# A change to a kernel

A Trainium2 kernel in Tile. Each change is traced through the code before it is run; then its result is given, and at the end why.

## The inputs

From the reference program:

~~~python
D_MODEL = 2048
BATCH = 1
SEQ = 256
DEPTH = 1
N_MIXERS = 3
N_HEADS = 16
HEAD_DIM = D_MODEL // N_HEADS
D_FF = 4 * D_MODEL
CONV_WIDTH = 31
MOBA_BLOCK = 256
MOBA_TOPK = 3
MOBA_Q_CHUNK = 16
FOX_Q_BLOCK = 128
NORM_EPS = 1e-6
NEG_INF = -1e30
LAYER_MIXERS = tuple(i % N_MIXERS for i in range(DEPTH))
N_CONV = LAYER_MIXERS.count(0)
N_MOBA = LAYER_MIXERS.count(1)
N_FOX = LAYER_MIXERS.count(2)
HEAD_DIM_2 = 128
N_HEADS_A = D_MODEL // 256
N_KV_A = max(1, N_HEADS_A // 4)
N_HEADS_B = D_MODEL // 256
GRID_W = 64
NA_ROWS = 8
NA_COLS = 16
Q_BLOCK = 128
ROPE_THETA = 10000.0
ROPE_AXIS_DIM = HEAD_DIM_2 // 2
D_FF_2 = -(-(8 * D_MODEL) // (3 * 256)) * 256
IN_SPLITS = (
    N_HEADS_A * HEAD_DIM_2,
    N_KV_A * HEAD_DIM_2,
    N_KV_A * HEAD_DIM_2,
    N_HEADS_B * HEAD_DIM_2,
    N_HEADS_B * HEAD_DIM_2,
    N_HEADS_B * HEAD_DIM_2,
    D_MODEL,
    D_MODEL,
)
D_IN = sum(IN_SPLITS)
_drawn_inputs = setup_inputs
def setup_inputs(seed=0):
    out = dict(first_inputs(seed))
    for name, value in second_inputs(seed + 1).items():
        if name != "x":
            out[name + "_2"] = value
    return out
def setup_inputs(seed=0):
    import zlib
    import numpy as np
    out = dict(_drawn_inputs(seed))
    spreads = {}
    factors = {'norm1_g': 4.596,
     'norm2_g': 3.33,
     'conv_b_in': 4.764,
     'conv_ln_g': 4.229,
     'conv_ln_b': 4.739,
     'conv_b_out': 2.927,
     'b_ada_2': 5.749,
     'norm1_w_2': 8.0,
     'q_norm_w_2': 8.0,
     'k_norm_w_2': 8.0,
     'nat_rpb_2': 51.242,
     'norm2_w_2': 6.909,
     'conv_dw_b': 3.667}
    for name, (base, spread) in spreads.items():
        noise = np.random.default_rng([zlib.crc32(name.encode()), seed]).standard_normal(out[name].shape)
        drawn = base * np.exp(spread * noise) if base else spread * noise
        out[name] = jnp.asarray(drawn.astype(out[name].dtype))
    for name, factor in factors.items():
        out[name] = (out[name] * factor).astype(out[name].dtype)
    return out
~~~

## The kernel

This version passes the check below. Parts that the changes do not touch are left out, as marked.

~~~python
import math
from contextlib import ExitStack, contextmanager
import numpy as np
import concourse.bass as bass
import concourse.tile as tile
from concourse import mybir
F32 = mybir.dt.float32
F32R = mybir.dt.float32r
AF = mybir.ActivationFunctionType
ALU = mybir.AluOpType
AX = mybir.AxisListType
P = 128
D = 2048
KB = D // P
S = 256
HD = 128
GRID_W = 64
NA_ROWS = 8
NA_COLS = 16
CONV_W = 31
D_FF = 8192
D_FF2 = 5632
EPS = 1e-6
SCALE = HD ** -0.5
FF_GROUPS = (16, 14, 14)
AHEAD = 1
CONV_PACE = 1.1
LN_STEPS = 6
WOUT_PACE = 1.2
MLP_PACE = 0.64
MERGE_PACE = 1.5
FFN_PACE = 0.18
QKV_PACE = 0.3
EARLY = 6
SLICES = 8
NATIVE = (8, 11, 14)
PE_CONV = (4, 10, 14, 15)
POOL_CONV = (1, 3, 5, 7, 9, 12)
NPROD = 8
NU = 7
PAD = 4
TAPS = 8
POOL_TAPS = 8
LAG = 2
RING = 6
QKV_ORDER = [8, 9, 10, 11, *range(8)] + [b + i for i in range(8) for b in (12, 20, 28)]
_VEC = [
    ("c", 16), ("c_2", 16), ("norm1_g", 16), ("norm2_g", 16), ("mod_b", 96),
    ("conv_b_in", 32), ("conv_dw_b", 16), ("conv_ln_g", 16), ("conv_ln_b", 16),
    ("conv_b_out", 16), ("norm1_w_2", 16), ("norm2_w_2", 16), ("b_ada_2", 96),
    ("final_w_2", 16), ("q_norm_w_2", 1), ("k_norm_w_2", 1), ("conv_dw_w", 16 * CONV_W),
    ("conv_pe_w", 32 * len(PE_CONV)),
]
VOFF = {}
# ... lines 55 to 58 left out
NVEC = _o
C_ID, C_COS, C_SIN, C_ROT, C_FLIP, C_MASK, C_REP, NCONST = 0, 128, 384, 640, 768, 896, 960, 992
class Builder:
    def __init__(self, ctx, tc, a):
        self.tc, self.nc, self.a = tc, tc.nc, a
        pool = lambda n, b, **k: ctx.enter_context(tc.tile_pool(name=n, bufs=b, **k))
        self.big = pool("big", 1)
        self.wp = pool("wp", 4)
        self.sp = pool("sp", 4)
        self.tp = pool("tp", 8)
        self.ps = pool("ps", 5, space=bass.MemoryType.PSUM)
        self.n = 0
        self.jobs = []
        self.rate = self.due = 0.0
        self.stages = []
        self.between = None
        self.plan, self.ahead = self.weights(), []
    @contextmanager
    def in_order(self):
        block = self.nc.cur_bb.bb.instructions
        n = len(block)
        yield
        last = {}
        for i in block[n:]:
            if i.engine in last:
                self.tc.add_manual_dep(
                    i, last[i.engine],
                    mybir.DependencyInfo(mybir.DependencyClass.NoSync, mybir.DependencyReason.DATA),
                    reason="in_order")
            last[i.engine] = i.name
    def nm(self, s):
        self.n += 1
        return f"{s}_{self.n}"
    def t1(self, w=S):
        return self.tp.tile([P, w], F32, tag="t1", name=self.nm("t1"))
    def t2(self):
        return self.tp.tile([P, 2, S], F32, tag="t2", bufs=2, name=self.nm("t2"))
    def small(self, w=16):
        return self.tp.tile([P, w], F32, tag="sm", bufs=4, name=self.nm("sm"))
    def keep(self, shape, name):
        return self.big.tile(shape, F32, tag=name, name=name)
    def mmps(self):
        return self.ps.tile([P, 2 * S], F32, tag="mm", name=self.nm("mm"))
    def aux(self):
        return self.ps.tile([P, 2 * S], F32, tag="aux", bufs=3, name=self.nm("aux"))
    def vec(self, name, i=0, n=1):
        o = VOFF[name] + i
        return self.vecs[:, o:o + n]
    def split(self, hi, lo, src):
        self.nc.scalar.copy(hi, src)
        self.nc.vector.tensor_tensor(out=lo, in0=src, in1=hi, op=ALU.subtract)
    def weights(self):
        a = self.a
        out = []
        for j in range(EARLY, 16):
            out += [(a["conv_in"][16 + j], 16, j not in NATIVE), (a["conv_in"][j], 16)]
        out += [(a["conv_out"][j], 16) for j in range(16)]
        for g in range(4):
            out += [(a["w1"][g * 16 + j], 16) for j in range(16)]
            out += [(a["w2"][j][:, g * D:(g + 1) * D], 16) for j in range(16)]
        out += [(a["win"][b], 16) for b in QKV_ORDER]
        out += [(a["win"][b], 16) for b in (36, 52)]
        for j in range(16):
            if j < 15:
                out += [(a["win"][b + j + 1], 16) for b in (36, 52)]
            out.append((a["oab"][j], 16))
        out += [(a["wout"][j], 16) for j in range(16)]
        f0 = 0
        for n in FF_GROUPS:
            out += [((a["wg"] if j % 2 == 0 else a["wu"])[f0 + j // 2], 16) for j in range(2 * n)]
            out += [(a["wd"][j][:, f0 * P:(f0 + n) * P], n) for j in range(16)]
            f0 += n
        return out
    def take(self):
        while self.plan and len(self.ahead) <= AHEAD:
            self.ahead.append(self.load_w(*self.plan.pop(0)))
        return self.ahead.pop(0)
    def load_w(self, src, nk=16, parted=True):
        w = self.wp.tile([P, nk, P], F32, tag="wf", name=self.nm("wf"))
        self.nc.sync.dma_start(out=w, in_=src.rearrange("p (k c) -> p k c", c=P))
        if not parted:
            return w
        parts = []
        for k0 in range(0, nk, 8):
            n = min(8, nk - k0)
            wh = self.sp.tile([P, n, P], F32R, tag="wh", name=self.nm("wh"))
            wl = self.sp.tile([P, n, P], F32R, tag="wl", name=self.nm("wl"))
            self.nc.scalar.copy(wh, w[:, k0:k0 + n, :])
            if self.between:
                self.between()
            self.nc.vector.tensor_tensor(out=wl, in0=w[:, k0:k0 + n, :], in1=wh, op=ALU.subtract)
            parts.append((wh, wl))
        return parts
    def mm(self, ps, w, k, x, first, last):
        wh, wl = w[k // 8]
        h, l = wh[:, k % 8, :], wl[:, k % 8, :]
        for i, (a, b) in enumerate(((h, 0), (h, 1), (l, 0))):
            self.nc.tensor.matmul(ps, lhsT=a, rhs=x[:, b], start=(first and i == 0), stop=(last and i == 2))
    def mm_group(self, ws, x, ks, xs=None):
        xs = xs or ks
        pss = [self.mmps()[:, :S] for _ in ws]
        for i, (k, kx) in enumerate(zip(ks, xs)):
            for ps, w in zip(pss, ws):
                self.mm(ps, w, k, x[:, kx], i == 0, i == len(ks) - 1)
        return pss
    def linear(self, n, x, nk, evict, step=None, lead=3):
        j = 0
        while j < n:
            g = lead if j == 0 else 1
            g = min(g, n - j)
            ws = [self.take() for i in range(g)]
            pss = self.mm_group(ws, x, list(range(nk)))
            for i in range(g):
                evict(j + i, pss[i])
                if step:
                    step()
            j += g
    def mod_part(self, src, part, cvec, bias, out):
        nc = self.nc
        H = D // 2
        red = self.small()
        for half in range(2):
            acc = self.wp.tile([P, H], F32, tag="acc", bufs=1, name=self.nm("acc"))
            c0 = part * D + half * H
            for k in range(0, KB, 2):
                w = self.wp.tile([P, 2, H], F32, tag="wf", name=self.nm("wm"))
                nc.sync.dma_start(out=w, in_=src[k * P:(k + 2) * P, c0:c0 + H].rearrange("(k p) c -> p k c", p=P))
                for i in range(2):
                    if k + i == 0:
                        nc.vector.tensor_scalar_mul(acc, w[:, 0], cvec[:, 0:1])
                    else:
                        nc.vector.scalar_tensor_tensor(out=acc, in0=w[:, i], scalar=cvec[:, k + i:k + i + 1], in1=acc,
                                                       op0=ALU.mult, op1=ALU.add)
                yield
            for g in range(2):
                tr = self.aux()
                for j in range(4):
                    nc.tensor.transpose(tr[:, j * P:(j + 1) * P], acc[:, (4 * g + j) * P:(4 * g + j + 1) * P],
                                        self.ident)
                nc.vector.tensor_reduce(out=red[:, 8 * half + 4 * g:8 * half + 4 * g + 4],
                                        in_=tr.rearrange("p (j k) -> p j k", k=P), op=ALU.add, axis=AX.X)
        nc.vector.tensor_add(out=out, in0=red, in1=bias)
        yield
    def mod_part_pe(self, src, part, cpad, bias, out):
        nc = self.nc
        row = self.aux()
        for k in range(KB):
            w = self.wp.tile([P, D], F32, tag="wf", name=self.nm("wm"))
            nc.sync.dma_start(out=w, in_=src[k * P:(k + 1) * P, part * D:(part + 1) * D])
            for j in range(4):
                nc.tensor.matmul(row[32 * j:32 * j + 32, :], lhsT=cpad[:, k], rhs=w[:, j * 512:(j + 1) * 512],
                                 start=(k == 0), stop=(k == KB - 1), skip_group_check=True)
            yield
        rows = self.t2().rearrange("p a t -> p (a t)")
        nc.scalar.copy(rows, row)
        tr = self.aux()
        for b in range(4):
            nc.tensor.transpose(tr[:, b * P:(b + 1) * P], rows[:, b * P:(b + 1) * P], self.ident)
        nc.vector.tensor_tensor(out=out.rearrange("p (j b) -> p j b", j=4),
                                in0=tr.rearrange("p (b j c) -> p j b c", b=4, j=4)[:, :, :, 0],
                                in1=bias.rearrange("p (j b) -> p j b", j=4), op=ALU.add)
        yield
    def run(self, gen):
        for _ in gen:
            pass
    def pace(self, rate, wait=0):
        self.rate, self.due = rate, -wait * rate
    def step(self, n=None):
        self.due += self.rate if n is None else n
        while self.due >= 1 and self.jobs:
            self.due -= 1
            while self.jobs:
                try:
                    next(self.jobs[0])
                    break
                except StopIteration:
                    self.jobs.pop(0)
        if not self.jobs:
            self.due = 0.0
    def flush(self):
        while self.jobs:
            self.step(1)
    def advance(self):
        for g in list(self.stages):
            try:
                next(g)
            except StopIteration:
                self.stages.remove(g)
    def rstd(self, ps, out=None):
        nc = self.nc
        v, y, t = self.t1(), self.t1(), self.t1()
        nc.scalar.activation(y, ps, AF.Abs_reciprocal_sqrt, bias=self.eps)
        nc.vector.tensor_scalar_add(v, ps, EPS)
        nc.vector.tensor_tensor(out=t, in0=y, in1=y, op=ALU.mult)
        nc.vector.scalar_tensor_tensor(out=t, in0=t, scalar=-0.5, in1=v, op0=ALU.mult, op1=ALU.mult)
        r = self.t1() if out is None else out
        nc.vector.scalar_tensor_tensor(out=r, in0=t, scalar=1.5, in1=y, op0=ALU.add, op1=ALU.mult)
        return r
    def warm_rsqrt(self, src):
        d = self.small(1)
        self.nc.scalar.activation(d, src, AF.Abs_reciprocal_sqrt, scale=0.0, bias=self.eps)
    def square_sum(self, ps, src, j):
        nc = self.nc
        if j == 0:
            self.sqs = self.tp.tile([P, S], F32, tag="sqs", bufs=1, name=self.nm("sqs"))
            nc.scalar.activation(self.sqs, src, AF.Square)
            return
        sq = self.t1()
        nc.scalar.activation(sq, src, AF.Square)
        if j < KB - 1:
            nc.vector.tensor_tensor(out=self.sqs, in0=self.sqs, in1=sq, op=ALU.add)
        if j == KB - 2:
            nc.tensor.matmul(ps, lhsT=self.ones_d, rhs=self.sqs, start=True, stop=False)
        if j == KB - 1:
            nc.tensor.matmul(ps, lhsT=self.ones_d, rhs=sq, start=False, stop=True)
    def sq_into(self, ps, src, first, last, ones=None):
        sq = self.t1()
        self.nc.scalar.activation(sq, src, AF.Square)
        self.nc.tensor.matmul(ps, lhsT=self.ones_d if ones is None else ones, rhs=sq, start=first, stop=last)
    def norm_to(self, dst, ps, a, b):
        nc = self.nc
        r = self.rstd(ps)
        for kb in range(KB):
            h = self.t1()
            nc.vector.scalar_tensor_tensor(out=h, in0=self.x[:, kb], scalar=a[:, kb:kb + 1], in1=r,
                                           op0=ALU.mult, op1=ALU.mult)
            nc.scalar.activation(dst[:, kb, 0], h, AF.Identity, bias=b[:, kb:kb + 1])
            nc.vector.scalar_tensor_tensor(out=dst[:, kb, 1], in0=h, scalar=b[:, kb:kb + 1], in1=dst[:, kb, 0],
                                           op0=ALU.add, op1=ALU.subtract)
    def gain(self, name, sc, g):
        t = self.keep([P, 16], name)
        self.nc.vector.scalar_tensor_tensor(out=t, in0=sc, scalar=1.0, in1=g, op0=ALU.add, op1=ALU.mult)
        return t
    def actHL(self, tag):
        t = self.big.tile([P, KB * 2 * S + 64], F32R, tag=tag, name=self.nm(tag))
        return t[:, 4:4 + KB * 2 * S].rearrange("p (k a t) -> p k a t", a=2, t=S)
    def head_norm_rope(self, q, w):
        nc = self.nc
        ps = self.aux()
        self.sq_into(ps[:, :S], q, True, True, ones=self.ones_h)
        r = self.rstd(ps[:, :S])
        nc.vector.scalar_tensor_tensor(out=q, in0=q, scalar=w, in1=r, op0=ALU.mult, op1=ALU.mult)
        yield
        yield
        rot = self.aux()
        nc.tensor.matmul(rot[:, :S], lhsT=self.rot, rhs=q, start=True, stop=True)
        ta, tb = self.t1(), self.t1()
        nc.vector.tensor_tensor(out=ta, in0=q, in1=self.cos, op=ALU.mult)
        nc.vector.tensor_tensor(out=tb, in0=rot[:, :S], in1=self.sin, op=ALU.mult)
        nc.vector.tensor_tensor(out=q, in0=ta, in1=tb, op=ALU.add)
    def tokens_first(self, v, out):
        nc = self.nc
        tr = self.aux()
        for kb in range(2):
            nc.tensor.transpose(tr[:, kb * P:(kb + 1) * P], v[:, kb * P:(kb + 1) * P], self.ident)
        nc.scalar.copy(out, tr[:, :S])
    def attend(self, q, k, v, dst, bias=None):
        nc = self.nc
        sc = self.aux()
        for b in range(2):
            nc.tensor.matmul(sc[:, b * S:(b + 1) * S], lhsT=q[:, b * P:(b + 1) * P], rhs=k,
                             start=(b == 0), stop=(b == 1), skip_group_check=True)
        p = self.t2()
        m, l = self.small(2), self.small(2)
        if bias is None:
            src = sc.rearrange("p (b k) -> p b k", b=2)
            scale = SCALE
        else:
            src = p
            scale = 1.0
            for b in range(2):
                nc.vector.scalar_tensor_tensor(out=p[:, b], in0=sc[:, b * S:(b + 1) * S], scalar=SCALE, in1=bias[b],
                                               op0=ALU.mult, op1=ALU.add)
        nc.vector.tensor_reduce(out=m, in_=src, op=ALU.max, axis=AX.X)
        nc.vector.tensor_scalar_mul(m, m, -scale)
        for b in range(2):
# ... lines 335 to 342 left out
        for kb in range(2):
# ... lines 344 to 349 left out
        for kb in range(2):
            nc.tensor.matmul(o[:, :S], lhsT=v[:, kb * P:(kb + 1) * P], rhs=pt[:, kb], start=(kb == 0), stop=(kb == 1))
        self.split(dst[:, 0], dst[:, 1], o[:, :S])
    def build(self):
# ... lines 354 to 369 left out
        self.eps = self.keep([P, 1], "eps")
        nc.vector.memset(self.eps, EPS)
        self.ones_h = self.keep([P, P], "ones_h")
# ... lines 373 to 376 left out
        mod = lambda b, i: mods[:, b * 96 + i * 16:b * 96 + (i + 1) * 16]
# ... lines 378 to 384 left out
        def mod_job_pe(i):
            return self.mod_part_pe(a["mod_w"], i - 2, cpad, self.vec("mod_b", i * 16, 16), mod(0, i))
        def mod_job(b, i):
            return self.mod_part(a["mod_w"] if b == 0 else a["w_ada"], i if b else i - 2, sc[:, b * 16:(b + 1) * 16],
                                 self.vec("mod_b" if b == 0 else "b_ada_2", i * 16, 16), mod(b, i))
        SH1, SC1, G1, SH2, SC2, G2 = range(6)
        front = self.big.tile([P, 2 * KB * S], F32, tag="uHL", name="front")
# ... lines 392 to 394 left out
        slots = self.big.tile([P, 4, D], F32, tag="m", name="slots")
        ring = [slots[:, n] for n in range(4)]
        ring += [front[:, KB * S + n * D:KB * S + (n + 1) * D] for n in range(RING - 4)]
        KS = KB // SLICES
        W = KS * P
        def load_mod(n):
            if n < 4 * SLICES:
                nc.sync.dma_start(out=ring[n % RING], in_=a["mod_a"][n // 4, n % 4])
        def load_early(s):
            out = []
            for c0, n in ((0, 8), (8, 4)):
                w = self.wp.tile([P, n * W], F32, tag="wf", name=self.nm("we"))
                nc.sync.dma_start(out=w, in_=a["cin0"][s][:, c0 * W:(c0 + n) * W])
                out += [w[:, q * W:(q + 4) * W] for q in range(0, n, 4)]
            return out
        def mod_slice(s):
            row = self.aux()
            for g in range(4):
                for i in range(4):
                    nc.tensor.matmul(row[32 * i:32 * i + 32, :], lhsT=cpad[:, 4 * g + i],
                                     rhs=ring[(4 * s + g) % RING][:, i * 512:(i + 1) * 512], start=(g == 0),
                                     stop=(g == 3), skip_group_check=True)
                load_mod(4 * s + g + RING)
            rows = self.t2().rearrange("p a t -> p (a t)")
            nc.scalar.copy(rows, row)
            return rows
        def scaled(s):
            for kb in range(s * KS, (s + 1) * KS):
                nc.vector.tensor_tensor(out=xn[:, kb], in0=x[:, kb], in1=r, op=ALU.mult)
        def h_slice(s, rows):
            tr = self.aux()
            for b in range(4):
                nc.tensor.matmul(tr[:, b:b + 1], lhsT=rows[:, b * P:(b + 1) * P], rhs=sel, start=(b == 0),
                                 stop=(b == 3), skip_group_check=True)
            k0 = s * KS
            scl, shf, av = mod(0, SC1)[:, k0:k0 + KS], mod(0, SH1)[:, k0:k0 + KS], a1[:, k0:k0 + KS]
            nc.vector.tensor_tensor(out=scl, in0=tr[:, :KS], in1=self.vec("mod_b", SC1 * 16 + k0, KS), op=ALU.add)
            nc.vector.scalar_tensor_tensor(out=av, in0=scl, scalar=1.0, in1=self.vec("norm1_g", k0, KS),
                                           op0=ALU.add, op1=ALU.mult)
            nc.vector.tensor_tensor(out=shf, in0=tr[:, KS:2 * KS], in1=self.vec("mod_b", SH1 * 16 + k0, KS),
                                    op=ALU.add)
            for kb in range(k0, k0 + KS):
                nc.scalar.activation(xn[:, kb], xn[:, kb], AF.Identity, scale=a1[:, kb:kb + 1],
                                     bias=mod(0, SH1)[:, kb:kb + 1])
                self.split(h[:, kb, 0], h[:, kb, 1], xn[:, kb])
        def split_early(w):
            wh = self.sp.tile([P, 4, KS, P], F32R, tag="wh", name=self.nm("wh"))
            wl = self.sp.tile([P, 4, KS, P], F32R, tag="wl", name=self.nm("wl"))
            self.split(wh.rearrange("p c k n -> p (c k n)"), wl.rearrange("p c k n -> p (c k n)"), w)
            return wh, wl
        def early(s, q, part, cs=range(4)):
            wh, wl = part
            for c in cs:
                i, half = divmod(4 * q + c, 2)
                dst = pairs[i][:, half * S:(half + 1) * S]
                for kk in range(KS):
                    k = s * KS + kk
                    for n, (w, b) in enumerate(((wh, 0), (wh, 1), (wl, 0))):
                        nc.tensor.matmul(dst, lhsT=w[:, c, kk], rhs=h[:, k, b],
                                         start=(k == 0 and n == 0 and half == 0),
                                         stop=(k == KB - 1 and n == 2 and half == 1), skip_group_check=True)
        pairs = [self.mmps() for i in range(EARLY - 1)] + [self.aux()]
        for n in range(4):
            load_mod(n)
        we = load_early(0)
        nc.sync.dma_start(out=const[:, :late_c], in_=a["const"][:, :late_c])
        we1 = load_early(1)
        for n in range(4, RING):
            load_mod(n)
        st = self.aux()
        for kb in range(KB):
            self.square_sum(st[:, :S], x[:, kb], kb)
        r = self.rstd(st[:, :S], out=self.tp.tile([P, S], F32, tag="rs", bufs=1, name="rs"))
        scaled(0)
        rows = mod_slice(0)
        parts = [split_early(we[0])]
        h_slice(0, rows)
        parts += [split_early(we[1]), split_early(we[2])]
        scaled(1)
        wait = []
        queues = {"dve": [], "pool": [], "pe": []}
        live = {}
        clock = [0]
        late, summed = [], []
        def into_mean(now):
            for due, i in [t for t in late if t[0] <= now]:
                late.remove((due, i))
                nc.tensor.matmul(mean[:, :S], lhsT=self.ones_d, rhs=co[:, i], start=not summed,
                                 stop=(len(summed) == KB - 1))
                summed.append(i)
        def tap(i, j):
            return self.vec("conv_dw_w", i * CONV_W + j)
        def done(i):
            late.append((clock[0] + LAG, i))
            del live[i % NU]
        def conv_pe(i, u):
            n = PE_CONV.index(i)
            wd, rep = wdiag[:, n % 2], reps[:, n % 2]
            wt = self.vec("conv_pe_w", 32 * n, 32)
            nc.vector.tensor_tensor(out=wd.rearrange("p (g c) -> p g c", c=32),
                                    in0=const[:, C_REP:C_REP + 32].unsqueeze(1).to_broadcast([P, 32, 32]),
                                    in1=wt.unsqueeze(2).to_broadcast([P, 32, 32]), op=ALU.mult)
            yield
            for gg in range(0, 4, 2):
                ps = self.mmps()
                for g in (gg, gg + 1):
                    for j in range(4):
                        nc.tensor.matmul(ps[32 * j:32 * j + 32, (g - gg) * S:(g - gg + 1) * S],
                                         lhsT=self.ident[:, 32 * g:32 * g + 32], rhs=u[:, PAD - j:PAD - j + S],
                                         start=(g == gg), stop=(g == gg + 1), skip_group_check=True)
                nc.scalar.copy(rep[:, gg * S:(gg + 2) * S], ps)
            yield
            acc = self.mmps()
            for q in range(8):
                for g in range(4):
                    w = wd[:, (8 * g + q) * 32:(8 * g + q + 1) * 32]
                    nc.tensor.matmul(acc[32 * g:32 * g + 32, 4 * q:S], lhsT=w,
                                     rhs=rep[:, g * S:(g + 1) * S - 4 * q], start=(q == 0), stop=(q == 7),
                                     skip_group_check=True)
            nc.scalar.activation(co[:, i], acc[:, :S], AF.Identity, bias=self.vec("conv_dw_b", i))
            done(i)
            yield
        def conv_pool(i, u):
            dst = co[:, i]
            nc.scalar.activation(dst, u[:, PAD:], AF.Identity, scale=tap(i, CONV_W - 1),
                                 bias=self.vec("conv_dw_b", i))
            for j in range(CONV_W - 2, -1, -1):
                s = CONV_W - 1 - j
                pr = prods[:, j % NPROD, :S - s]
                nc.scalar.activation(pr, u[:, PAD:PAD + S - s], AF.Identity, scale=tap(i, j))
                nc.gpsimd.tensor_tensor(out=dst[:, s:], in0=dst[:, s:], in1=pr, op=ALU.add)
                if j == 0:
                    done(i)
                yield
        def conv_dve(i, u):
            acc = self.mmps()[:, :S]
            nc.vector.tensor_scalar_mul(acc, u[:, PAD:], tap(i, CONV_W - 1))
            for j in range(CONV_W - 2, -1, -1):
                s = CONV_W - 1 - j
                nc.vector.scalar_tensor_tensor(out=acc[:, s:], in0=u[:, PAD:PAD + S - s], scalar=tap(i, j),
                                               in1=acc[:, s:], op0=ALU.mult, op1=ALU.add)
                if j == 0:
                    nc.scalar.activation(co[:, i], acc, AF.Identity, bias=self.vec("conv_dw_b", i))
                    done(i)
                yield
        def taps(**n):
            for name, count in n.items():
                q = queues[name]
                while q and count:
                    try:
                        next(q[0])
                        count -= 1
                    except StopIteration:
                        q.pop(0)
        def glu(i, a_ps, sg):
            while i % NU in live:
                taps(**{live[i % NU]: 1})
            u = us[:, i % NU]
            nc.vector.scalar_tensor_tensor(out=u[:, PAD:], in0=a_ps, scalar=self.vec("conv_b_in", i), in1=sg,
                                           op0=ALU.add, op1=ALU.mult)
            kind = "pe" if i in PE_CONV else "pool" if i in POOL_CONV else "dve"
            live[i % NU] = kind
            queues[kind].append({"pe": conv_pe, "pool": conv_pool, "dve": conv_dve}[kind](i, u))
        def early_glu(i):
            sg = self.t1()
            nc.scalar.activation(sg, pairs[i][:, :S], AF.Sigmoid, bias=self.vec("conv_b_in", i + 16))
            glu(i, pairs[i][:, S:], sg)
        for s in range(SLICES):
# ... lines 563 to 580 left out
            else:
                room = self.big.tile([P, KB * S + NU * (PAD + S) + 8 * S], F32, tag="m", name="room")
# ... lines 583 to 603 left out
        def turn():
            clock[0] += 1
            self.step()
            taps(dve=TAPS - 4, pool=POOL_TAPS, pe=1)
            into_mean(clock[0])
        for i in range(EARLY, KB):
# ... lines 610 to 617 left out
            turn()
            nc.scalar.activation(sg, ps[:, :S], AF.Sigmoid, bias=self.vec("conv_b_in", i + 16))
            ps = self.mm_group([w], h, range(KB))[0]
            if i < KB - 1:
                w = self.take()
            turn()
            glu(i, ps[:, :S], sg)
        self.between = None
        while any(queues.values()):
            clock[0] += 1
# ... lines 628 to 631 left out
        while len(self.jobs) > 2:
            self.step(1)
        var = self.aux()
        mn = self.t1()
        nc.scalar.copy(mn, mean[:, :S])
        for kb in range(KB):
            (nc.gpsimd if kb % 8 in (2, 5, 7) else nc.vector).tensor_tensor(
                out=co[:, kb], in0=co[:, kb], in1=mn, op=ALU.subtract)
            self.sq_into(var[:, :S], co[:, kb], kb == 0, kb == KB - 1)
            if kb % 2:
                self.step(LN_STEPS / 8)
        r = self.rstd(var[:, :S])
        pinned.close()
        self.pace(WOUT_PACE)
        s = self.actHL("uHL")
        for kb in range(KB):
            nc.vector.tensor_tensor(out=co[:, kb], in0=co[:, kb], in1=r, op=ALU.mult)
            t = self.t1()
            nc.scalar.activation(t, co[:, kb], AF.Silu, scale=self.vec("conv_ln_g", kb),
                                 bias=self.vec("conv_ln_b", kb))
            self.split(s[:, kb, 0], s[:, kb, 1], t)
        def residual(j, ps, g, stat, part=None):
            src = x[:, j]
            if part is not None:
                src = part[:, j]
                nc.vector.scalar_tensor_tensor(out=src, in0=src, scalar=g[:, j:j + 1], in1=x[:, j],
                                               op0=ALU.mult, op1=ALU.add)
            nc.vector.scalar_tensor_tensor(out=x[:, j], in0=ps, scalar=g[:, j:j + 1], in1=src,
                                           op0=ALU.mult, op1=ALU.add)
            self.square_sum(stat, x[:, j], j)
        def partial(j, ps, part, first):
            if first:
                nc.scalar.copy(part[:, j], ps)
            else:
                nc.vector.tensor_tensor(out=part[:, j], in0=part[:, j], in1=ps, op=ALU.add)
        g1 = self.keep([P, 36], "g1")[:, :16]
        nc.vector.tensor_scalar_add(g1, mod(0, G1), 1.0)
        st = self.aux()
        for j in range(16):
            ps = self.mm_group([self.take()], s, range(KB))[0]
            t = self.t1()
            nc.scalar.activation(t, ps[:, :S], AF.Identity, bias=self.vec("conv_b_out", j))
            nc.vector.scalar_tensor_tensor(out=x[:, j], in0=t, scalar=g1[:, j:j + 1], in1=x[:, j],
                                           op0=ALU.mult, op1=ALU.add)
            self.square_sum(st[:, :S], x[:, j], j)
            self.step()
        self.flush()
        a2 = self.gain("a2", mod(0, SC2), self.vec("norm2_g", 0, 16))
        h = self.actHL("hHL")
        self.norm_to(h, st[:, :S], a2, mod(0, SH2))
        self.flush()
        self.jobs = [mod_job(0, G2)] + [mod_job(1, i) for i in (SC1, SH1, G1)]
        self.pace(MLP_PACE, 4)
        g2 = self.keep([P, 16], "g2")
        st = self.aux()
        ya = self.big.tile([P, KB, S], F32, tag="m", name="ya1")
        for g in range(4):
            u = self.actHL("uHL")
            def ev_up(j, ps, u=u):
                r, v = self.t1(), self.t1()
                nc.scalar.activation(r, ps, AF.Relu)
                nc.scalar.activation(v, r, AF.Square)
                self.split(u[:, j, 0], u[:, j, 1], v)
            self.linear(16, h, KB, ev_up, step=self.step,
                        lead=3 if g == 0 else 1)
            if g < 3:
                self.linear(16, u, KB, lambda j, ps, g=g: partial(j, ps, ya, g == 0), step=self.step, lead=1)
            else:
                self.flush()
                nc.vector.tensor_scalar_add(g2, mod(0, G2), 1.0)
                self.linear(16, u, KB, lambda j, ps: residual(j, ps, g2, st[:, :S], ya), lead=1)
        self.flush()
        a3 = self.gain("a3", mod(1, SC1), self.vec("norm1_w_2", 0, 16))
        h = self.actHL("hHL")
        self.norm_to(h, st[:, :S], a3, mod(1, SH1))
        NB = 8 * 6 * GRID_W
        att = self.big.tile([P, NB + 19 * S], F32, tag="m", name="att")
        bias = att[:, :NB].rearrange("p (h i c) -> p h i c", h=8, i=6)
        rows = att[:, NB:].rearrange("p (n t) -> p n t", t=S)
        kv, qg, vr = rows[:, 0:4], rows[:, 4:12], rows[:, 16:19]
        qk = rows[:, 12:16].rearrange("p (i n) t -> p i n t", n=2)
        rpb = a["rpb"]
        def build_bias():
            for hh in range(8):
                raw = self.t2().rearrange("p a t -> p (a t)")[:, :6 * GRID_W]
                for rl in range(2):
                    src = bass.AP(tensor=rpb.tensor, offset=(hh * 15 + 5 - rl) * 127, ap=[[1, 64], [127, 6], [1, 64]])
                    nc.sync.dma_start(out=raw[rl * 64:(rl + 1) * 64].rearrange("p (i c) -> p i c", i=6), in_=src)
                yield
                ps = self.aux()
                nc.tensor.matmul(ps[:, :6 * GRID_W], lhsT=self.flip, rhs=raw, start=True, stop=True)
                nc.vector.tensor_tensor(out=bias[:, hh], in0=ps[:, :6 * GRID_W].rearrange("p (i c) -> p i c", i=6),
                                        in1=mask.unsqueeze(1).to_broadcast([P, 6, GRID_W]), op=ALU.add)
        y = self.actHL("uHL")
        self.stages = [build_bias()]
        def value(t, out):
            self.tokens_first(t, out)
            yield
        def gqa(i):
            yield from self.attend(qg[:, i], kv[:, i // 4], kv[:, 2 + i // 4], y[:, i])
        def nat(t, i):
            v = vr[:, i % 3]
            self.tokens_first(t, v)
            bb = bias[:, i].rearrange("p i c -> p (i c)")
            yield from self.attend(qk[:, i % 2, 0], qk[:, i % 2, 1], v, y[:, 8 + i],
                                   bias=(bb[:, 2 * GRID_W:6 * GRID_W], bb[:, :4 * GRID_W]))
        def ev_qkv(j, ps):
            blk = QKV_ORDER[j]
            new = None
            if blk < 10:
                t = qg[:, blk] if blk < 8 else kv[:, blk - 8]
                nc.scalar.copy(t, ps)
                new = self.head_norm_rope(t, self.vec("q_norm_w_2" if blk < 8 else "k_norm_w_2"))
            elif blk < 12:
                t = self.t1()
                nc.scalar.copy(t, ps)
                new = value(t, kv[:, blk - 8])
            elif blk < 28:
                n, i = (blk - 12) // 8, (blk - 12) % 8
                nc.scalar.copy(qk[:, i % 2, n], ps)
                if n:
                    new = gqa(i)
            else:
                t = self.t1()
                nc.scalar.copy(t, ps)
                new = nat(t, blk - 28)
            self.advance()
            if new is not None:
                self.stages.append(new)
        self.jobs = [mod_job(1, SC2), mod_job(1, SH2)]
        self.pace(QKV_PACE)
        self.linear(len(QKV_ORDER), h, KB, ev_qkv, step=self.step)
        m = self.actHL("m")
        def gates(j):
            out = []
            for b in (36 + j, 52 + j):
                g = self.t1()
                nc.scalar.activation(g, self.mm_group([self.take()], h, range(16))[0], AF.Sigmoid)
                out.append(g)
                self.advance()
            return out
        nxt = gates(0)
        for j in range(16):
            sa, sb = nxt
            if j < 15:
                nxt = gates(j + 1)
            while self.stages:
                self.advance()
            w = self.take()
            oa = self.mm_group([w], y, range(8))[0]
            nc.vector.tensor_tensor(out=sa, in0=sa, in1=oa, op=ALU.mult)
            ob = self.mm_group([w], y, range(8, 16))[0]
            nc.vector.tensor_tensor(out=sb, in0=sb, in1=ob, op=ALU.mult)
            nc.vector.tensor_tensor(out=sa, in0=sa, in1=sb, op=ALU.add)
            self.split(m[:, j, 0], m[:, j, 1], sa)
            self.step(MERGE_PACE)
        self.flush()
        self.warm_rsqrt(sb[:, 0:1])
        st = self.aux()
        self.linear(16, m, KB,
                    lambda j, ps: residual(j, ps, mod(1, G1), st[:, :S]), lead=1)
        a4 = self.gain("a4", mod(1, SC2), self.vec("norm2_w_2", 0, 16))
        h = self.actHL("hHL")
        self.norm_to(h, st[:, :S], a4, mod(1, SH2))
        self.jobs = [mod_job(1, G2)]
        self.pace(FFN_PACE, 4)
        st = self.aux()
        ya = self.big.tile([P, KB, S], F32, tag="m", name="ya2")
        f0 = 0
        for gi, n in enumerate(FF_GROUPS):
            u = self.actHL("uHL")
            tmp = {}
            def ev_ff(j, ps, u=u, tmp=tmp):
                if j % 2 == 0:
                    g = self.t1()
                    nc.scalar.activation(g, ps, AF.Silu)
                    tmp[j] = g
                else:
                    g = tmp.pop(j - 1)
                    v = self.t1()
                    nc.vector.tensor_tensor(out=v, in0=ps, in1=g, op=ALU.mult)
                    self.split(u[:, j // 2, 0], u[:, j // 2, 1], v)
            self.linear(2 * n, h, KB, ev_ff,
                        step=self.step, lead=3 if gi == 0 else 1)
            if gi < 2:
                self.linear(16, u, n, lambda j, ps, gi=gi: partial(j, ps, ya, gi == 0), step=self.step, lead=1)
            else:
                self.flush()
                self.warm_rsqrt(u[:, n - 1, 0, 0:1])
                def ev_last(j, ps):
                    residual(j, ps, mod(1, G2), st[:, :S], ya)
                    if j < KB - 1:
                        nc.scalar.activation(ya[:, j], x[:, j], AF.Identity, scale=self.vec("final_w_2", j))
                self.linear(16, u, n, ev_last, lead=1)
            f0 += n
        r = self.rstd(st[:, :S])
        out = a["out"].rearrange("p (k t) -> p k t", t=S)
        k0 = 0
        for n in (4, 4, 4, 2, 2):
            for kb in range(k0, k0 + n):
                if kb < KB - 1:
                    nc.vector.tensor_tensor(out=ya[:, kb], in0=ya[:, kb], in1=r, op=ALU.mult)
                else:
                    nc.vector.scalar_tensor_tensor(out=ya[:, kb], in0=x[:, kb], scalar=self.vec("final_w_2", kb),
                                                   in1=r, op0=ALU.mult, op1=ALU.mult)
            nc.sync.dma_start(out=out[:, k0:k0 + n], in_=ya[:, k0:k0 + n])
            k0 += n
def _constants():
    f = np.float32
    t = np.arange(S)
    inv = (f(10000.0) ** (-np.arange(0, 64, 2, dtype=f) / f(64))).astype(f)
    ang = np.concatenate([(t // GRID_W).astype(f)[:, None] * inv, (t % GRID_W).astype(f)[:, None] * inv], axis=1)
    c = np.zeros((P, NCONST), f)
    c[:, C_COS:C_COS + S] = np.repeat(np.cos(ang).T, 2, axis=0)
    c[:, C_SIN:C_SIN + S] = np.repeat(np.sin(ang).T, 2, axis=0)
    for i in range(HD // 2):
        c[2 * i + 1, C_ROT + 2 * i] = -1.0
        c[2 * i, C_ROT + 2 * i + 1] = 1.0
    for r in range(2):
        for i in range(GRID_W):
            c[r * GRID_W + GRID_W - 1 - i, C_FLIP + r * GRID_W + i] = 1.0
    c[:, C_ID:C_ID + P] = np.eye(P, dtype=f)
    col = np.arange(P) % GRID_W
    cs = np.clip(col - NA_COLS // 2, 0, GRID_W - NA_COLS)[:, None]
    kc = np.arange(GRID_W)[None]
    c[:, C_REP:C_REP + 32] = np.tile(np.eye(32, dtype=f), (4, 1))
    c[:, C_MASK:C_MASK + GRID_W] = np.where((kc >= cs) & (kc < cs + NA_COLS), 0.0, -1e30)
    return c
def _blocks(w):
    k, n = w.shape
    return np.ascontiguousarray(w.reshape(k // P, P, n // P, P).transpose(2, 1, 0, 3)).reshape(n // P, P, k)
def _slices(w):
    n = D // SLICES
    v = w[:, :2 * D].reshape(4, 4, P, 2, SLICES, n)[:, :, :, ::-1]
    return np.ascontiguousarray(v.transpose(4, 0, 2, 1, 3, 5)).reshape(SLICES, 4, P, 8 * n)
def _early(blocks):
    order = [b + i for i in range(EARLY) for b in (KB, 0)]
    v = blocks[order].reshape(2 * EARLY, P, SLICES, KB // SLICES, P)
    return np.ascontiguousarray(v.transpose(2, 1, 0, 3, 4)).reshape(SLICES, P, -1)
def _packed_taps(w, b):
    v = np.pad(w[::-1, b * P:(b + 1) * P], ((0, 1), (0, 0)))
    return np.ascontiguousarray(v.reshape(8, 4, 4, 32).transpose(1, 3, 2, 0)).reshape(P, 32)
def _layout(i):
    i = {k: np.asarray(v) for k, v in i.items()}
    cols = []
    for name, w in _VEC:
# ... lines 878 to 881 left out
        if name == "conv_dw_w":
            v = v[0].reshape(CONV_W, KB, P).transpose(2, 1, 0).reshape(P, -1)
        else:
            v = v.reshape(w, P).T
        cols.append(v)
# ... lines 887 to 906 left out
def kernel(**inputs):
# ... lines 908 to 912 left out
    for name, arr in arrays.items():
        a[name] = nc.dram_tensor(f"in_{name}_dram", arr.shape, mybir.dt.from_np(arr.dtype), kind="ExternalInput").ap()
    a["out"] = nc.dram_tensor("out_0_dram", (P, KB * S), F32, kind="ExternalOutput").ap()
# ... lines 916 to 921 left out
~~~

## The check

Each version is built for the chip and then run in the instruction-level simulator with its race detector on. The run must end, and the outputs must be finite and agree with the reference within bounds. A version can fail by a data race, a semaphore race, a deadlock, NaN or inf, wrong values, a read of memory that it has not written, or a refusal by the build. The simulator fills memory that was never written with NaN and refuses most reads of bytes that still belong to an earlier tile. Tile gives a tile its slot at its first write; tiles of one tag take their slots in the order in which the code first writes them, while other ready work may be reordered; a deadlock over slots is found when the kernel is built.

## Change 1, to the kernel above

~~~diff
--- before.py
+++ after.py
@@ -72,14 +72,17 @@
         self.rate = self.due = 0.0
         self.stages = []
         self.between = None
+        self.held = ExitStack()
         self.plan, self.ahead = self.weights(), []
     @contextmanager
-    def in_order(self):
+    def in_order(self, engine=None):
         block = self.nc.cur_bb.bb.instructions
         n = len(block)
         yield
         last = {}
         for i in block[n:]:
+            if engine is not None and i.engine != engine:
+                continue
             if i.engine in last:
                 self.tc.add_manual_dep(
                     i, last[i.engine],
@@ -161,13 +164,17 @@
             for ps, w in zip(pss, ws):
                 self.mm(ps, w, k, x[:, kx], i == 0, i == len(ks) - 1)
         return pss
-    def linear(self, n, x, nk, evict, step=None, lead=3):
+    def linear(self, n, x, nk, evict, step=None, lead=3, to_norm=False):
         j = 0
         while j < n:
             g = lead if j == 0 else 1
             g = min(g, n - j)
             ws = [self.take() for i in range(g)]
+            if to_norm and j == n - 1:
+                self.held.enter_context(self.in_order(mybir.EngineType.PE))
             pss = self.mm_group(ws, x, list(range(nk)))
+            if j == 0:
+                self.held.close()
             for i in range(g):
                 evict(j + i, pss[i])
                 if step:
@@ -244,11 +251,14 @@
                 next(g)
             except StopIteration:
                 self.stages.remove(g)
-    def rstd(self, ps, out=None):
+    def rstd(self, ps, out=None, eps=True):
         nc = self.nc
-        v, y, t = self.t1(), self.t1(), self.t1()
-        nc.scalar.activation(y, ps, AF.Abs_reciprocal_sqrt, bias=self.eps)
-        nc.vector.tensor_scalar_add(v, ps, EPS)
+        v, y, t = self.t1() if eps else ps, self.t1(), self.t1()
+        if eps:
+            nc.scalar.activation(y, ps, AF.Abs_reciprocal_sqrt, bias=self.eps)
+            nc.vector.tensor_scalar_add(v, ps, EPS)
+        else:
+            nc.scalar.activation(y, ps, AF.Abs_reciprocal_sqrt)
         nc.vector.tensor_tensor(out=t, in0=y, in1=y, op=ALU.mult)
         nc.vector.scalar_tensor_tensor(out=t, in0=t, scalar=-0.5, in1=v, op0=ALU.mult, op1=ALU.mult)
         r = self.t1() if out is None else out
@@ -257,27 +267,36 @@
     def warm_rsqrt(self, src):
         d = self.small(1)
         self.nc.scalar.activation(d, src, AF.Abs_reciprocal_sqrt, scale=0.0, bias=self.eps)
-    def square_sum(self, ps, src, j):
+    def keep_busy(self, n):
+        ps = self.aux()
+        for _ in range(n):
+            self.nc.tensor.matmul(ps[:, :S], lhsT=self.ones_h, rhs=self.x[:, 0], start=True, stop=True)
+    def square_sum(self, ps, src, j, busy=(2, 4)):
         nc = self.nc
         if j == 0:
             self.sqs = self.tp.tile([P, S], F32, tag="sqs", bufs=1, name=self.nm("sqs"))
             nc.scalar.activation(self.sqs, src, AF.Square)
             return
         sq = self.t1()
-        nc.scalar.activation(sq, src, AF.Square)
         if j < KB - 1:
-            nc.vector.tensor_tensor(out=self.sqs, in0=self.sqs, in1=sq, op=ALU.add)
+            nc.scalar.activation(sq, src, AF.Square)
+            nc.vector.scalar_tensor_tensor(out=self.sqs, in0=self.sqs, scalar=KB * EPS if j == 1 else 0.0, in1=sq,
+                                           op0=ALU.add, op1=ALU.add)
+        else:
+            nc.vector.tensor_tensor(out=sq, in0=src, in1=src, op=ALU.mult)
         if j == KB - 2:
             nc.tensor.matmul(ps, lhsT=self.ones_d, rhs=self.sqs, start=True, stop=False)
         if j == KB - 1:
+            self.keep_busy(busy[0])
             nc.tensor.matmul(ps, lhsT=self.ones_d, rhs=sq, start=False, stop=True)
+            self.keep_busy(busy[1])
     def sq_into(self, ps, src, first, last, ones=None):
         sq = self.t1()
         self.nc.scalar.activation(sq, src, AF.Square)
         self.nc.tensor.matmul(ps, lhsT=self.ones_d if ones is None else ones, rhs=sq, start=first, stop=last)
     def norm_to(self, dst, ps, a, b):
         nc = self.nc
-        r = self.rstd(ps)
+        r = self.rstd(ps, eps=False)
         for kb in range(KB):
             h = self.t1()
             nc.vector.scalar_tensor_tensor(out=h, in0=self.x[:, kb], scalar=a[:, kb:kb + 1], in1=r,
@@ -463,8 +482,8 @@
             load_mod(n)
         st = self.aux()
         for kb in range(KB):
-            self.square_sum(st[:, :S], x[:, kb], kb)
-        r = self.rstd(st[:, :S], out=self.tp.tile([P, S], F32, tag="rs", bufs=1, name="rs"))
+            self.square_sum(st[:, :S], x[:, kb], kb, busy=(0, 0))
+        r = self.rstd(st[:, :S], out=self.tp.tile([P, S], F32, tag="rs", bufs=1, name="rs"), eps=False)
         scaled(0)
         rows = mod_slice(0)
         parts = [split_early(we[0])]
@@ -668,7 +687,10 @@
         nc.vector.tensor_scalar_add(g1, mod(0, G1), 1.0)
         st = self.aux()
         for j in range(16):
-            ps = self.mm_group([self.take()], s, range(KB))[0]
+            w = self.take()
+            if j == KB - 1:
+                self.held.enter_context(self.in_order(mybir.EngineType.PE))
+            ps = self.mm_group([w], s, range(KB))[0]
             t = self.t1()
             nc.scalar.activation(t, ps[:, :S], AF.Identity, bias=self.vec("conv_b_out", j))
             nc.vector.scalar_tensor_tensor(out=x[:, j], in0=t, scalar=g1[:, j:j + 1], in1=x[:, j],
@@ -699,7 +721,7 @@
             else:
                 self.flush()
                 nc.vector.tensor_scalar_add(g2, mod(0, G2), 1.0)
-                self.linear(16, u, KB, lambda j, ps: residual(j, ps, g2, st[:, :S], ya), lead=1)
+                self.linear(16, u, KB, lambda j, ps: residual(j, ps, g2, st[:, :S], ya), lead=1, to_norm=True)
         self.flush()
         a3 = self.gain("a3", mod(1, SC1), self.vec("norm1_w_2", 0, 16))
         h = self.actHL("hHL")
@@ -789,7 +811,7 @@
         self.warm_rsqrt(sb[:, 0:1])
         st = self.aux()
         self.linear(16, m, KB,
-                    lambda j, ps: residual(j, ps, mod(1, G1), st[:, :S]), lead=1)
+                    lambda j, ps: residual(j, ps, mod(1, G1), st[:, :S]), lead=1, to_norm=True)
         a4 = self.gain("a4", mod(1, SC2), self.vec("norm2_w_2", 0, 16))
         h = self.actHL("hHL")
         self.norm_to(h, st[:, :S], a4, mod(1, SH2))
@@ -824,16 +846,16 @@
                         nc.scalar.activation(ya[:, j], x[:, j], AF.Identity, scale=self.vec("final_w_2", j))
                 self.linear(16, u, n, ev_last, lead=1)
             f0 += n
-        r = self.rstd(st[:, :S])
+        r = self.rstd(st[:, :S], eps=False)
         out = a["out"].rearrange("p (k t) -> p k t", t=S)
         k0 = 0
         for n in (4, 4, 4, 2, 2):
-            for kb in range(k0, k0 + n):
-                if kb < KB - 1:
-                    nc.vector.tensor_tensor(out=ya[:, kb], in0=ya[:, kb], in1=r, op=ALU.mult)
-                else:
-                    nc.vector.scalar_tensor_tensor(out=ya[:, kb], in0=x[:, kb], scalar=self.vec("final_w_2", kb),
-                                                   in1=r, op0=ALU.mult, op1=ALU.mult)
+            m = min(n, KB - 1 - k0)
+            nc.vector.tensor_tensor(out=ya[:, k0:k0 + m], in0=ya[:, k0:k0 + m],
+                                    in1=r.unsqueeze(1).to_broadcast([P, m, S]), op=ALU.mult)
+            if m < n:
+                nc.vector.scalar_tensor_tensor(out=ya[:, KB - 1], in0=x[:, KB - 1], scalar=self.vec("final_w_2", KB - 1),
+                                               in1=r, op0=ALU.mult, op1=ALU.mult)
             nc.sync.dma_start(out=out[:, k0:k0 + n], in_=ya[:, k0:k0 + n])
             k0 += n
 def _constants():
~~~

### Trace

1. The diff, hunk by hunk.
- `__init__`: adds `self.held`, an `ExitStack`. `in_order` gains an engine filter.
- `linear`: gains `to_norm`, which enters `in_order(PE)` before the group of the last j. The stack is closed after the first `mm_group` of any `linear`.
- `rstd`: `eps=False` takes v from the PSUM operand and drops the bias tile.
- `keep_busy`: a new `aux` tile with n matmuls of `ones_h` on `x[:, 0]`.
- `square_sum`: adds `KB * EPS` at j = 1, squares on VectorE at j = 15, and makes two `keep_busy` calls.
- `norm_to`, the first norm and the last norm use `eps=False`. The first norm passes `busy=(0, 0)`.
- conv_out loop: `take` is hoisted and `in_order` is entered at j = 15. Two `linear` calls get `to_norm=True`.
- Tail: one broadcast multiply per output group.

2. Is epsilon still added exactly once? At j = 0 `self.sqs` is written by Square. At j = 1 it becomes (sqs + 16e-6) + sq, and for j = 2 to 14 the constant is 0.0. The matmul with `ones_d` sums 128 partitions. The memset of `ones_d` is in left-out lines, but the same matrix forms `mean` over all D channels and the old mean square to which EPS was added, so its value is 1/2048. The addition is then 128 * 16e-6 / 2048 = 1e-6 = EPS. Block 15 enters through its own `sq` and adds no constant. The sum matches the old one to rounding.

3. Does any `eps=False` caller receive a sum without EPS? `norm_to` is called three times, after conv_out, after the MLP and after the attention output. Each `st` there is filled by `square_sum`, directly or through `residual`. The first norm and the last norm are filled the same way. The users of `sq_into`, namely `var` and `head_norm_rope`, call `rstd` with the default `eps=True`. The two sets do not mix.

4. Operands of the new `rstd`: `v, y, t = self.t1() if eps else ps, ...` parses as a conditional followed by two tiles. ScalarE reads `ps` and writes `y`. VectorE squares `y` into `t`, then reads t from SBUF and `ps` as `in1`. That is a single PSUM tensor input, which the Trainium skill's PSUM page permits. The VectorE read of `ps` depends on `t`, hence on the ScalarE read, so the two reads of that bank are serial.

5. Block 15 in `square_sum`: `tensor_tensor(out=sq, in0=src, in1=src)` has both inputs in SBUF at the same start partition and dtype F32. `sq` is written before the matmul that reads it. At j = 14 the branch `j < KB - 1` is taken, so sqs holds blocks 0 to 14 before `start=True, stop=False`. Block 15 closes the group, and all 16 blocks are counted once.

6. Can `keep_busy` spoil the open group in `st`? Its matmuls carry `start=True` between the two halves of the `st` group. The skill's PSUM page says such a matmul clears bits across the whole 2 KiB bank it writes. `aux` allocates `[P, 512]` F32, a full bank, and `st` is still live, so the new tile lies in another bank. `st` keeps its bits.

7. What do the busy matmuls read? `x[:, 0]` was written at j = 0 of the same residual and in the input load before that; Tile tracks that write and the next write of `x[:, 0]` in a later residual. `ones_h` is created in `build` before the jobs, with its fill in left-out lines, and `head_norm_rope` reads it unguarded. Nobody reads the result, so no unwritten byte can reach an output. With `busy=(0, 0)` two tiles are named and never written. A slot is given at the first write, so they take none.

8. Do three `aux` slots suffice? At conv_out j = 15 the live tiles are `st`, possibly one job's `row` if a `mod_part_pe` is in progress, and one busy tile, which makes 3. The second busy tile can take the first one's slot once its 2 matmuls are done. A `tr` in a job is used and read before that job yields. `mean` and `var` were last read before `pinned.close()` and the conv_out loop. At the MLP end and the last FFN group, `self.flush()` ran first. At the attention output, stages were drained and jobs flushed. There only `st` and one or two busy tiles are live, so the order as written always fits.

9. Does the longer ordering span create a cycle or stay open? Trips: conv_out j = 15 enters, and MLP g = 0 at j = 0 closes after its 3-wide group. Later `linear` calls close an empty stack. MLP g = 3 enters at j = 15, and the QKV `linear` closes at j = 0. The attention output closes empty at j = 0, enters at j = 15, and the FFN's first `linear` closes it. No entry is left open, and `ExitStack` can be used again after `close`. Each edge goes from a PE instruction to the previous PE instruction in program order, so it runs with the data edges. Slots per tag are also taken in program order, and step 8 shows that this order fits.

10. What lies inside those spans on PE? From conv_out there are the j = 15 group, busy matmuls, the closing `st` matmul, job matmuls and transposes reached by `step` and `flush`, and 3 groups of the MLP. Each transpose waits for `rows`, whose DMA, PE and ScalarE work is earlier in the code. Those `wf` loads are also first written in code order, with prefetched weights among them. Weights already in `ahead` were loaded earlier and do not need a later PE instruction. `w = self.take()` moved only before the context entry, so plan order is unchanged.

11. Tail: k0 = 0, 4, 8, 12, 14 with n = 4, 4, 4, 2, 2 gives m = 4, 4, 4, 2, 1. The broadcasts cover blocks 0 to 14. At k0 = 14, m < n and block 15 comes from `x`. Blocks 0 to 14 of `ya` were scaled by `final_w_2` in `ev_last`, so each is multiplied once by r. Is `r.unsqueeze(1)` on a whole tile usable? `unsqueeze(1).to_broadcast` appears on `mask` and on slices of `const`, and whole tiles take `rearrange`. The views are `[P, m, S]` on both sides. The name `m` replaces the merge tile's name only after its last use. Each DMA follows the writes it reads.

12. Weighing: no step found a fault. The riskiest new access is the `start=True` matmul inside the open `st` group, closed by `aux` taking a whole bank while `st` is live. The remaining doubt is over slots under the long PE ordering, answered by program order fitting in three `aux` slots. The forecast is a pass.

Verdict before the run: it passes the check (chance of passing: 85 in 100).

### Result

The version deadlocked.

~~~text
DeadlockException: Deadlock detected!
Tile wh_521_4719 (needed by I-4721, InstTensorCopy from kernel.py::149) is waiting for a slot of tag 'wh' of pool 'sp' (bufs=4); all of that tag's slots are held by wh_477_4520, wh_479_4524, wh_516_4709, wh_518_4713.
Tile wf_555_5032 (needed by I-5033, InstDMACopy from kernel.py::141) is waiting for a slot of tag 'wf' of pool 'wp' (bufs=4); all of that tag's slots are held by wf_520_4717, wf_525_4727, wf_539_4902, wf_547_4967.
Tile t2_1574_13434 (needed by I-13435, InstDMACopy from kernel.py::741) is waiting for a slot of tag 't2' of pool 'tp' (bufs=2); all of that tag's slots are held by t2_1563_13405, t2_1565_13412.
If the tiles on a line above must be live at the same time, raise bufs= for their tag or give some of them another tag.
  line 938, in kernel: with tile.TileContext(nc) as tc, ExitStack() as ctx:
~~~

## Trying a fix

The tag `wh` of `sp` has four slots, and each parted 16-block weight takes two. In the first MLP `linear`, `lead=3`: wh_477 and wh_479 are its first weight, wh_516 and wh_518 its second, and wh_521 starts the third. `mm_group` goes k by k over the three weights. The span opened at conv_out j = 15 closes only after that group, so every PE instruction keeps code order. The third weight's k = 0 matmul then precedes the first weight's k = 7 matmul, yet needs wh_521, which waits for wh_477 until that k = 7 matmul. The `wf` line follows; the `t2` line is likely downstream too. `self.held.close()` after `mm_group` set it off. QKV and the first FFN group have the same slip. A repair must leave three-wide groups unordered; closing before `mm_group` mends all three.

~~~diff
--- before.py
+++ after.py
@@ -173,7 +173,7 @@
             if to_norm and j == n - 1:
                 self.held.enter_context(self.in_order(mybir.EngineType.PE))
-            pss = self.mm_group(ws, x, list(range(nk)))
             if j == 0:
                 self.held.close()
+            pss = self.mm_group(ws, x, list(range(nk)))
             for i in range(g):
                 evict(j + i, pss[i])
~~~

The edges still cover the last one-wide group, the busy matmuls, the closing `st` matmul and any job matmuls. The three-wide group carries none, so the first weight can finish and free its `wh` slots, as in the passing kernel. It reads `h`, so data edges still put it after the norm. A job's transposes within the conv_out span and the folded epsilon remain untested risks, but both follow code order or arithmetic that closes. A pass is likely. Chance of passing: 87 in 100.

The patched version passed the check.

The patch cures the fault: the patched version passed, though it was not run on a chip. It gives up the edges over the three-wide group, also behind the MLP and attention-output spans, which no run tested alone. "A repair must leave three-wide groups unordered" is too strong: a two-wide group needs four `wh` parts and fits, and finishing one weight before the next would also break the cycle.

## Why change 1 failed

The rule comes from the code together with the message: a chain of edges in program order is safe only if every tag used inside it fits its slots in exactly that order. `in_order` makes such a chain out of the PE instructions in the span, and an interleaved group wants the first part of every one of its weights at its first k. The kernel before the change had no such edges there, so PE could run the first weights' matmuls ahead and free their parts.

On a chip. The build stops while the instructions are being ordered, so no program exists and nothing reaches a chip.

The trace in hindsight. Step 9 went wrong: "Slots per tag are also taken in program order, and step 8 shows that this order fits." Step 8 counted only `aux`. The fit of `wh` and `wl` was assumed, although step 9 itself noted that the close comes after the "3-wide group".

Step 10 listed "3 groups of the MLP" without noting that `mm_group` interleaves them over k. Its remark about weights already in `ahead`, true in itself, covers only the first of the three: the other two are loaded inside the span.

The printed code gave the count before any run: `self.sp = pool("sp", 4)`, two parts per parted weight in `load_w`, `lead=3`, and `for ps, w in zip(pss, ws)` inside the k loop. Step 12's "program order fitting in three `aux` slots" repeats the same gap.

To carry over. When a change forces program order on an engine, recount every pool tag used inside the ordered span, weight tiles included, along that exact order. An interleaved group needing more tiles than slots can depend on the reordering that the change removes.
